# A change to a kernel

A Trainium2 kernel in Tile for eight cores. Each change is traced through the code before it is run; then its result is given, and at the end why.

## The inputs

From the reference program:

~~~python
D_MODEL = 2048
BATCH = 1
SEQ = 512
DEPTH = 1
N_MIXERS = 4
PLE_DIM = 256
EPS = 1e-6
BLOCK = 128
SWA_HEADS = 32
SWA_KV_HEADS = 4
SWA_HEAD_DIM = 64
SWA_GROUP = SWA_HEADS // SWA_KV_HEADS
SWA_WIDTH = SWA_HEADS * SWA_HEAD_DIM
SWA_KV_WIDTH = SWA_KV_HEADS * SWA_HEAD_DIM
WINDOW = 128
REL_BUCKETS = 32
REL_MAX_DIST = 128
CONV_WIDTH = D_MODEL
CONV_TAPS = 3
SSM_WIDTH = D_MODEL
SSM_GROUP = 16
SSM_STATE = 64
SSM_GROUPS = SSM_WIDTH // SSM_GROUP
DT_MIN = 1e-3
DT_MAX = 1e-1
FOX_HEADS = 32
FOX_HEAD_DIM = 64
FOX_WIDTH = FOX_HEADS * FOX_HEAD_DIM
kernel_name = 'hybrid_swa_conv_s5_fox_trunk'
~~~

The reference program's inputs, by name, type and shape, before any split over the cores:

~~~text
x: bfloat16 [1, 512, 2048]
p: bfloat16 [1, 1, 512, 256]
norm_g: bfloat16 [1, 2048]
final_g: bfloat16 [2048]
rel_bias: bfloat16 [32, 32]
swa_w_in: bfloat16 [1, 2048, 4608]
swa_w_out: bfloat16 [1, 2048, 2048]
swa_sinks: bfloat16 [1, 32]
conv_w_in: bfloat16 [0, 2048, 8192]
conv_kernel: bfloat16 [0, 3, 2048]
conv_w_out: bfloat16 [0, 2048, 2048]
ssm_w_in: bfloat16 [0, 2048, 4096]
ssm_lam_re: bfloat16 [0, 128, 64]
ssm_lam_im: bfloat16 [0, 128, 64]
ssm_log_dt: bfloat16 [0, 128]
ssm_b_re: bfloat16 [0, 128, 64, 16]
ssm_b_im: bfloat16 [0, 128, 64, 16]
ssm_c_re: bfloat16 [0, 128, 16, 64]
ssm_c_im: bfloat16 [0, 128, 16, 64]
ssm_d: bfloat16 [0, 2048]
ssm_w_glu: bfloat16 [0, 2048, 4096]
ssm_b_glu: bfloat16 [0, 4096]
ssm_w_out: bfloat16 [0, 2048, 2048]
fox_w_in: bfloat16 [0, 2048, 8192]
fox_w_fg: bfloat16 [0, 2048, 32]
fox_b_fg: bfloat16 [0, 32]
fox_w_out: bfloat16 [0, 2048, 2048]
ple_proj: bfloat16 [1, 256, 2048]
ple_norm: bfloat16 [1, 2048]
ple_gate: bfloat16 [1, 2048, 2048]
~~~

## The kernel

This version passes the check below. Parts that the changes do not touch are left out, as marked.

~~~python
import numpy as np
import concourse.bass as bass
from concourse import mybir
BF = mybir.dt.bfloat16
FP = mybir.dt.float32
HF = mybir.dt.float16
AF = mybir.ActivationFunctionType
ALU = mybir.AluOpType
AX = mybir.AxisListType
EPS = 1e-6
NEG = -1.0e30
GROUPS = [list(range(8))]
def input_shard_spec():
    return {}
def _bucket_onehot():
# ... lines 16 to 23 left out
    oh = np.zeros((33, 384), np.float32)
    for i in range(384):
        dist = 255 - i
        if 0 <= dist <= 127:
            oh[bucket[dist], i] = 1.0
        else:
            oh[32, i] = NEG
    return oh.astype(ml_dtypes.bfloat16)
class _Plan:
    HOP = 0.2
    SAME = {"PE": 0.0, "DVE": 0.07, "ACT": 0.1, "POOL": 0.1, "DMA": 0.0}
# ... lines 35 to 38 left out
        self.slots = {tag: [[0.0, f"{tag}{i}"] for i in range(n)] for tag, n in slots.items()}
        self.tag_of = {}
        self.users = {}
        self.H = {}
    def op(self, eng, dur, fn, r=(), w=(), new=None, prio=0.0, lat=0.0, at=0.0):
        r = r.split() if isinstance(r, str) else list(r)
        w = w.split() if isinstance(w, str) else list(w)
        o = dict(eng=eng, dur=dur, fn=fn, prio=prio, lat=lat, at=at, deps=set(), new={}, uses=[], n=len(self.ops))
        if new:
            for part in new.split():
                key, tag = part.split(":")
                self.tag_of[key] = tag
                o["new"][key] = tag
                if key not in w:
                    w.append(key)
        for k in r:
            assert k in self.lastw, k
            o["deps"].add(self.lastw[k])
            self.readers.setdefault(k, []).append(o["n"])
        for k in w:
            if k in self.lastw:
                o["deps"].add(self.lastw[k])
            for q in self.readers.get(k, []):
                if q != o["n"]:
                    o["deps"].add(q)
            self.lastw[k] = o["n"]
            self.readers[k] = []
        for k in set(r) | set(w):
            if k in self.tag_of:
                o["uses"].append(k)
                self.users.setdefault(k, set()).add(o["n"])
        self.ops.append(o)
    def run(self, alloc):
# ... lines 72 to 75 left out
        while pend:
            best = {}
            for o in pend.values():
                if any(d not in end for d in o["deps"]):
                    continue
                ok, t = True, max(free.get(o["eng"], 0.0), o["at"])
# ... lines 82 to 85 left out
                for k, tag in o["new"].items():
# ... lines 87 to 92 left out
                if ok:
                    best.setdefault(o["eng"], []).append((t, o["prio"], o["n"]))
            assert best, "planner deadlock"
            picks = []
            for e, c in best.items():
                t0 = min(c)[0]
                t, p, n = min((x for x in c if x[0] <= t0 + 0.06), key=lambda x: (x[1], x[2]))
                picks.append((t, n))
            t, n = min(picks)
            o = pend.pop(n)
            for k, tag in o["new"].items():
                s = min((s for s in self.slots[tag]), key=lambda s: s[0])
                self.slots[tag].remove(s)
                slot_of[k] = s
                self.H[k] = alloc(tag, s[1])
            o["t"] = t
            o["fn"]()
            free[o["eng"]] = t + o["dur"]
            end[n] = t + o["dur"] + o["lat"]
            for k in o["uses"]:
                left[k].discard(n)
                last_use[k] = max(last_use.get(k, 0.0), end[n] + self.HOP)
                if not left[k]:
                    s = slot_of[k]
                    self.slots[self.tag_of[k]].append([last_use[k], s[1]])
        self.makespan = max(end.values())
def kernel(tc, ins, outs):
    nc = tc.nc
    import ml_dtypes
    x = ins["x"][0]
    w_in = ins["swa_w_in"][0]
    w_out = ins["swa_w_out"][0]
    pgate = ins["ple_gate"][0]
    out = outs[0][0]
    onehot_d = nc.inline_tensor(_bucket_onehot(), name="onehot_c")
    pid = nc.sync.partition_id()
    pidp = nc.gpsimd.partition_id()
    kvh = pid // 2
    ET = mybir.EngineType
    with (
        tc.sbuf_pool(name="sb", bufs=1) as sb,
        tc.sbuf_pool(name="wk", bufs=1) as wk,
        tc.tile_pool(name="dr", bufs=1, space=bass.MemoryType.DRAM) as dr,
        tc.psum_pool(name="psA", bufs=1) as psA,
        tc.manual_schedule(engines={ET.PE, ET.DVE, ET.Activation, ET.Pool, ET.SP}),
    ):
        oT = [sb.tile([128, 8, 256], BF, name=f"oT{b}") for b in range(4)]
        xT1 = [sb.tile([128, 8, 129], FP, name=f"xTg{b}") for b in range(4)]
        fin = [sb.tile([128, 8, 129], FP, name=f"fin{b}") for b in range(4)]
        oT = [sb.tile([128, 8, 256], BF, name=f"oT{b}") for b in range(4)]
        xT1 = [sb.tile([128, 8, 129], FP, name=f"xTg{b}") for b in range(4)]
        fin = [sb.tile([128, 8, 129], FP, name=f"fin{b}") for b in range(4)]
        shapes = {
            "ps": ([128, 512], FP),
            "P": ([128, 4, 256], HF),
            "PT": ([128, 2, 4, 128], HF),
            "gs": ([128, 4, 64], FP),
            "og": ([128, 256], BF),
            "snd": ([128, 256], BF),
            "x1b": ([128, 256], BF),
            "snd2": ([128, 129], FP),
            "th": ([128, 256], FP),
            "x2": ([128, 256], FP),
            "snd3": ([128, 129], FP),
# ... lines 157 to 163 stand in the diff
            shape, dt = shapes[tag]
            return (psA if tag == "ps" else wk).tile(shape, dt, name=name)
        def bf(key, n):
            return H[key][:].bitcast(BF)[:, 0:n]
# ... lines 168 to 174 stand in the diff
        wo = [sb.tile([128, 4, 256], BF, name=f"wo{c}") for c in range(4)]
        pg = [sb.tile([128, 4, 256], BF, name=f"pg{c}") for c in range(4)]
        xs = sb.tile([128, 4, 256], BF, name="xs")
        pn = sb.tile([128, 4, 256], BF, name="pn")
        proj = sb.tile([128, 2, 256], BF, name="proj")
# ... lines 180 to 200 stand in the diff
            load(f"wo{c}", wo[c][:], colslice(w_out, c, mine), 256)
        for c in range(4):
            load(f"pg{c}", pg[c][:], colslice(pgate, c, mine), 256)
        identF = sb.tile([128, 128], FP, name="identF")
        identB = sb.tile([128, 128], BF, name="identB")
        identH = sb.tile([128, 128], HF, name="identH")
        flipB = sb.tile([128, 128], BF, name="flipB")
        oh = sb.tile([33, 384], BF, name="oh")
        relb = sb.tile([33, 4], BF, name="relb")
        sink = sb.tile([128, 4], BF, name="sink")
        g3 = sb.tile([128, 256], BF, name="g3")
        gcf = sb.tile([128, 16], FP, name="gcf")
        g2f = sb.tile([128, 16], FP, name="g2f")
        nhalf = sb.tile([128, 4], FP, name="nhalf")
# ... lines 215 to 227 stand in the diff
        qT = [sb.tile([128, 2, 256], HF, name=f"qT{g}") for g in range(2)]
        kT = sb.tile([128, 512], HF, name="kT")
        vT = sb.tile([128, 512], HF, name="vT")
        vc = [sb.tile([128, 64], HF, name=f"vc{b}") for b in range(4)]
        vp = [sb.tile([128, 64], HF, name=f"vp{b}") for b in range(4)]
        sg = [sb.tile([128, 256], FP, name=f"sg{b}") for b in range(4)]
        eh = [sb.tile([128, 256], FP, name=f"eh{b}") for b in range(4)]
        xe = [sb.tile([128, 256], FP, name=f"xe{b}") for b in range(4)]
        pT = sb.tile([128, 2, 512], BF, name="pT")
        junk = sb.tile([128, 512], BF, name="junk")
        negm = [sb.tile([128, 4], FP, name=f"negm{b}") for b in range(4)]
        den = [sb.tile([128, 4], FP, name=f"den{b}") for b in range(4)]
        rden = [sb.tile([128, 4], FP, name=f"rden{b}") for b in range(4)]
        rs = [sb.tile([128, 4], FP, name=f"rs{b}") for b in range(4)]
        V, A, G, T = nc.vector, nc.scalar, nc.gpsimd, nc.tensor
        COL = 0.000515
        def pe(cols, fn, **kw):
            op("PE", cols * COL, fn, **kw)
        def consts():
            def f():
                G.memset(identF[:], 0.0)
                G.affine_select(out=identF[:], in_=identF[:], compare_op=ALU.not_equal, fill=1.0, base=0,
                                pattern=[[-1, 128]], channel_multiplier=1)
            op("POOL", 0.5, f, w="identF", prio=-9)
            def f():
                V.tensor_copy(out=identB[:], in_=identF[:])
            op("DVE", 0.15, f, r="identF", w="identB", prio=-9)
# ... lines 255 to 264 stand in the diff
            def f():
                G.memset(flipB[:], 0.0)
                G.affine_select(out=flipB[:], in_=flipB[:], compare_op=ALU.not_equal, fill=1.0, base=-127,
                                pattern=[[1, 128]], channel_multiplier=1)
            op("POOL", 0.5, f, w="flipB", prio=-6)
            op("POOL", 0.5, lambda: G.dma_start(
                out=sink[:], in_=ins["swa_sinks"][0:1, bass.ds(pidp * 4, 4)].broadcast_to((128, 4))),
               w="sink", lat=3, prio=-6)
            op("POOL", 0.5, lambda: G.dma_start(out=g2row[:], in_=ins["ple_norm"][0].rearrange("(k p) -> k p", p=128)),
               w="g2row", lat=3, prio=-5)
            op("POOL", 0.5, lambda: G.dma_start(
                out=g3[:],
# ... lines 277 to 294 stand in the diff
            op("DVE", 0.08, lambda: V.tensor_copy(out=dst[:], in_=bf(k, 16)), r=k, w=dkey, prio=prio)
        def wscale(c):
            def sc(dst, src, key, d, prio):
                def f():
                    for k in range(4):
                        V.tensor_scalar(out=dst[c][:, k, :], in0=src(k), scalar1=gcf[:, 4 * c + k:4 * c + k + 1],
                                        scalar2=None, op0=ALU.mult)
                op("DVE", d, f, r="gcf", w=key, prio=prio)
# ... lines 303 to 327 stand in the diff
            new = (lambda k: f"{k}{g}:ps") if first else (lambda k: None)
            def fq():
# ... lines 330 to 359 stand in the diff
                for b in range(2):
                    T.matmul(H[f"prb{g}"][:, b * 128:(b + 1) * 128], rr[g][:, b:b + 1].broadcast_to((128, 128)), identF[:],
                             start=True, stop=True)
            pe(1024, f, r=f"rr{g} identF", new=f"prb{g}:ps", prio=pr - 5)
            op("ACT", 0.4, lambda: A.copy(rbc[g][:], H[f"prb{g}"][:, 0:256]), r=f"prb{g}", w=f"rbc{g}", prio=pr - 5)
        def evac(g):
            pr = 3 if g == 0 else 17
            ts = slice(g * 256, g * 256 + 256)
            op("DVE", 0.62, lambda: V.scalar_tensor_tensor(
                out=qT[g][:], in0=H[f"pq{g}"][:].rearrange("p (m t) -> p m t", m=2), scalar=0.125,
                in1=rbc[g][:].unsqueeze(1).broadcast_to((128, 2, 256)), op0=ALU.mult, op1=ALU.mult),
               r=f"pq{g} rbc{g}", w=f"qT{g}", prio=pr)
            for h in range(2):
                hs = slice(64 * h, 64 * h + 64)
                op("DVE", 0.335, lambda hs=hs: V.tensor_tensor(out=kT[hs, ts], in0=H[f"pkv{g}"][0:64, 0:256],
                                                               in1=rbc[g][0:64, :], op=ALU.mult),
                   r=f"pkv{g} rbc{g}", w=f"kT{g}{h}", prio=pr)
            op("DVE", 0.335, lambda: V.tensor_tensor(out=vT[64:128, ts], in0=H[f"pkv{g}"][64:128, 0:256],
                                                     in1=rbc[g][64:128, :], op=ALU.mult),
               r=f"pkv{g} rbc{g}", w=f"vT{g}", prio=pr + 1)
            def f():
                pv = hf(f"pv{g}", 128).rearrange("p (b d) -> p b d", b=2)
                for b in range(2):
                    t0 = (2 * g + b) * 128
                    T.transpose(pv[:, b, :], vT[64:128, t0:t0 + 128], identH[64:128, 64:128])
            pe(200, f, r=f"vT{g} identH", new=f"pv{g}:ps", prio=pr + 1)
            def f():
                pv = hf(f"pv{g}", 128).rearrange("p (b d) -> p b d", b=2)
                for b in range(2):
                    V.tensor_copy(out=vc[2 * g + b][:], in_=pv[:, b, :])
                    if 2 * g + b < 3:
                        V.tensor_scalar(out=vp[2 * g + b][:], in0=pv[:, b, :], scalar1=vmask[:], scalar2=None, op0=ALU.mult)
            op("DVE", 0.5, f, r=f"pv{g} vmask", w=f"vv{g}", prio=pr + 1)
            for b in range(2):
                B = 2 * g + b
                gp = lambda b=b: H[f"pg{g}"][:, b * 256:(b + 1) * 256]
                op("ACT", 0.45, lambda B=B, b=b, gp=gp: A.activation(out=sg[B][:], in_=gp(), func=AF.Tanh, scale=rr[g][:, 2 + b:3 + b]),
                   r=f"pg{g} rr{g}", w=f"sg{B}", prio=pr + 3)
                op("DVE", 0.335, lambda B=B, gp=gp: V.scalar_tensor_tensor(out=sg[B][:], in0=sg[B][:], scalar=1.0, in1=gp(),
                                                                           op0=ALU.add, op1=ALU.mult),
                   r=f"pg{g}", w=f"sg{B}", prio=pr + 3)
        def att(b):
            pr = 10 + b
            g, bo = b // 2, b % 2
            t0 = b * 128
            w = 129 if b == 0 else 256
            bt, bk = (bias0, "bias0") if b == 0 else (bias, "bias")
# ... lines 407 to 449 stand in the diff
            op("DVE", 0.2, f, r=[f"den{b}{h}" for h in range(4)] + [f"rr{g}"], w=f"rden{b}", prio=pr + 1)
            op("POOL", 0.62, lambda: G.tensor_tensor(out=H[f"gs{b}"][:], in0=sg[b][:].rearrange("p (h d) -> p h d", h=4),
                                                     in1=rden[b][:].unsqueeze(2).broadcast_to((128, 4, 64)), op=ALU.mult),
               r=f"sg{b} rden{b}", new=f"gs{b}:gs", prio=pr)
            def f():
                O = H[f"O{b}"][:, 0:256].rearrange("p (h d) -> p h d", h=4)
                for h in range(4):
                    if b > 0:
                        T.matmul(O[:, h, :], H[f"PT{b}"][:, 0, h, :], vp[b - 1][:], start=True, stop=False)
                    T.matmul(O[:, h, :], H[f"PT{b}"][:, 1, h, :], vc[b][:], start=b == 0, stop=True)
            pe(256 * len(pts) + 300, f, r=[f"PT{b}j{j}" for j in pts] + [f"PT{b}", f"vv{g}"] + ([f"vv{g-1}"] if b == 2 else []),
               new=f"O{b}:ps", prio=pr)
            op("DVE", 0.335, lambda: V.tensor_tensor(out=H[f"og{b}"][:], in0=H[f"O{b}"][:, 0:256],
                                                     in1=H[f"gs{b}"][:].rearrange("p h d -> p (h d)"), op=ALU.mult),
               r=f"O{b} gs{b}", new=f"og{b}:og", prio=pr)
            def f():
                for i in range(2):
                    T.transpose(bf(f"po{b}", 256)[:, i * 128:(i + 1) * 128], H[f"og{b}"][:, i * 128:(i + 1) * 128], identB[:])
            pe(256, f, r=f"og{b} identB", new=f"po{b}:ps", prio=pr)
            op("DVE", 0.2, lambda: V.tensor_copy(out=H[f"snd{b}"][:], in_=bf(f"po{b}", 256)), r=f"po{b}",
               new=f"snd{b}:snd", prio=pr)
# ... lines 471 to 479 stand in the diff
                def f(c=c):
                    for k in range(4):
                        r, i = 2 * c + k // 2, k % 2
                        T.matmul(H[f"Y{b}"][:, 0:256], oT[b][:, r, i * 128:(i + 1) * 128], wo[c][:, k, :],
# ... lines 484 to 500 stand in the diff
            def f():
                V.tensor_reduce(out=rs[b][:, col:col + 1], in_=src, axis=AX.X, op=ALU.add)
                V.tensor_scalar(out=rs[b][:, col:col + 1], in0=rs[b][:, col:col + 1], scalar1=mul / 2048, scalar2=mul * EPS,
                                op0=ALU.mult, op1=ALU.add)
            op("DVE", 0.3, f, r=skey, w=f"rsa{b}{col}", prio=pr)
            op("POOL", 0.5, lambda: G.tensor_tensor(out=rs[b][:, col + 1:col + 2], in0=rs[b][:, col:col + 1],
                                                    in1=nhalf[:, 0:1], op=ALU.pow),
               r=f"rsa{b}{col} nhalf", w=f"rs{b}{col}", prio=pr)
        def zstage(b):
            pr = 40 + b
            rstd(b, xT1[b][:, :, 128], f"xT1{b}", 4.0, pr, 0)
            for c in range(4):
                def f(c=c):
                    xb = xT1[b][:].bitcast(BF)
                    for k in range(4):
                        r, i = 2 * c + k // 2, k % 2
                        T.matmul(H[f"Z{b}"][:, 0:256], xb[:, r, i * 128:(i + 1) * 128], pgs[c][:, k, :],
                                 start=c == 0 and k == 0, stop=c == 3 and k == 3)
# ... lines 519 to 534 stand in the diff
            op("DVE", 0.7, lambda: V.tensor_scalar(out=H[f"ot{b}"][:], in0=fin[b][:].bitcast(BF)[:, :, 0:256],
                                                   scalar1=rs[b][:, 3:4], scalar2=None, op0=ALU.mult),
# ... lines 537 to 543 stand in the diff
                    for b in range(4):
                        T.transpose(bf(f"pp{k}", 512)[:, b * 128:(b + 1) * 128], pn[:, b, k * 128:(k + 1) * 128], identB[:])
                pe(512, f, r="pn identB", new=f"pp{k}:ps", prio=25)
                op("DVE", 0.35, lambda k=k: V.tensor_copy(out=pT[:, k, :], in_=bf(f"pp{k}", 512)), r=f"pp{k}", w=f"pT{k}", prio=25)
            for b in range(4):
                def f(b=b):
                    for k in range(2):
                        T.matmul(H[f"E{b}"][:, 0:256], pT[:, k, b * 128:(b + 1) * 128], proj[:, k, :], start=k == 0, stop=k == 1)
# ... lines 552 to 572 stand in the diff
            att(0)
# ... lines 574 to 580 stand in the diff
            att(2)
            att(3)
            embed()
            pgscale()
            for b in range(4):
                ystage(b)
            for b in range(4):
                zstage(b)
            for b in range(4):
                final(b)
            pl.run(alloc)
~~~

## The check

Each version is built for the chip and then run in the instruction-level simulator with its race detector on. The run must end, and the outputs must be finite and agree with the reference within bounds. A version can fail by a data race, a semaphore race, a deadlock, NaN or inf, wrong values, a read of memory that it has not written, or a refusal by the build. The simulator fills memory that was never written with NaN and refuses most reads of bytes that still belong to an earlier tile. Tile gives a tile its slot at its first write; tiles of one tag take their slots in the order in which the code first writes them, while other ready work may be reordered; a deadlock over slots is found when the kernel is built.

## Change 1, to the kernel above

~~~diff
--- before.py
+++ after.py
@@ -157,7 +157,7 @@
             "ot": ([128, 8, 256], BF),
         }
         pl = _Plan({"ps": 8, "P": 2, "PT": 2, "gs": 2, "og": 2, "snd": 2, "x1b": 2, "snd2": 2, "th": 2, "x2": 2,
-                    "snd3": 2, "ot": 2})
+                    "snd3": 2, "ot": 4})
         H = pl.H
         op = pl.op
         def alloc(tag, name):
@@ -168,7 +168,7 @@
         def hf(key, n):
             return H[key][:].bitcast(HF)[:, 0:n]
         xsrc = x.rearrange("(b p) f -> p b f", p=128)
-        xn = [[sb.tile([128, 2, 512], BF, name=f"xn{g}{c}") for c in range(4)] for g in range(2)]
+        xn = [sb.tile([128, 2, 512], BF, name=f"xn{c}") for c in range(4)]
         wq = [sb.tile([128, 4, 256], BF, name=f"wq{c}") for c in range(4)]
         wkv = [sb.tile([128, 4, 2, 64], BF, name=f"wkv{c}") for c in range(4)]
         wg = [sb.tile([128, 4, 256], BF, name=f"wg{c}") for c in range(4)]
@@ -180,21 +180,25 @@
         grow = sb.tile([16, 128], BF, name="grow")
         g2row = sb.tile([16, 128], BF, name="g2row")
         def load(key, dst, src, kb):
-            op("DMA", max(kb / 322.0, 0.36), lambda: nc.sync.dma_start(out=dst, in_=src), w=key, lat=1.9, at=1.0)
+            op("DMA", max(kb / 325.0, 0.03), lambda: nc.sync.dma_start(out=dst, in_=src), w=key, lat=0.75, at=1.2)
         def colslice(t, c, sl):
             return t[c * 512:(c + 1) * 512, :].rearrange("(k p) f -> p k f", p=128)[:, :, sl]
         mine = bass.ds(pid * 256, 256)
+        def load_x(c):
+            load(f"xn{c}", xn[c][:], xsrc[:, 0:2, c * 512:(c + 1) * 512], 256)
+        load_x(0)
+        load("grow", grow[:], ins["norm_g"][0].rearrange("(k p) -> k p", p=128), 4)
+        load_x(1)
         for c in range(4):
-            load(f"xn0{c}", xn[0][c][:], xsrc[:, 0:2, c * 512:(c + 1) * 512], 256)
+            load(f"wq{c}", wq[c][:], colslice(w_in, c, mine), 256)
+            load(f"wkv{c}", wkv[c][:, :, 0, :], colslice(w_in, c, bass.ds(2048 + kvh * 64, 64)), 117)
+            load(f"wkv{c}", wkv[c][:, :, 1, :], colslice(w_in, c, bass.ds(2304 + kvh * 64, 64)), 117)
+            load(f"wg{c}", wg[c][:], colslice(w_in, c, bass.ds(2560 + pid * 256, 256)), 256)
             if c == 0:
-                load("grow", grow[:], ins["norm_g"][0].rearrange("(k p) -> k p", p=128), 4)
-            load(f"wq{c}", wq[c][:], colslice(w_in, c, mine), 256)
-            load(f"wkv{c}", wkv[c][:, :, 0, :], colslice(w_in, c, bass.ds(2048 + kvh * 64, 64)), 110)
-            load(f"wkv{c}", wkv[c][:, :, 1, :], colslice(w_in, c, bass.ds(2304 + kvh * 64, 64)), 110)
-            load(f"wg{c}", wg[c][:], colslice(w_in, c, bass.ds(2560 + pid * 256, 256)), 256)
-        for c in range(4):
-            load(f"xn1{c}", xn[1][c][:], xsrc[:, 2:4, c * 512:(c + 1) * 512], 256)
-        load("xs", xs[:], xsrc[:, :, mine], 256)
+                load("xs1", xs[:, 2:4, :], xsrc[:, 2:4, mine], 128)
+            if c < 2:
+                load_x(c + 2)
+        load("xs0", xs[:, 0:2, :], xsrc[:, 0:2, mine], 128)
         load("pn", pn[:], ins["p"][0, 0].rearrange("(b p) f -> p b f", p=128), 256)
         load("proj", proj[:], ins["ple_proj"][0].rearrange("(k p) f -> p k f", p=128)[:, :, mine], 128)
         for c in range(4):
@@ -215,13 +219,19 @@
         vmask = sb.tile([128, 1], FP, name="vmask")
         bias = sb.tile([128, 4, 256], BF, name="bias")
         bias0 = sb.tile([128, 4, 129], BF, name="bias0")
+        hk = sb.tile([128, 4, 256], BF, name="hk")
+        zcol = sb.tile([128, 1], HF, name="zcol")
+        zw = sb.tile([128, 256], BF, name="zw")
         rsb = sb.tile([4, 384], BF, name="rsb")
         wqs = [t[:].bitcast(HF) for t in wq]
         wkvs = [t[:].rearrange("p k a b -> p k (a b)").bitcast(HF) for t in wkv]
         wgs = [t[:].bitcast(HF) for t in wg]
         pgs = [t[:].bitcast(HF) for t in pg]
-        xT = [[sb.tile([128, 4, 256], BF, name=f"xT{g}{c}") for c in range(4)] for g in range(2)]
-        ssq = [sb.tile([128, 2, 4], FP, name=f"ssq{g}") for g in range(2)]
+        xT = [sb.tile([128, 4, 256], BF, name=f"xT{c}") for c in range(4)]
+        xg = sb.tile([128, 8, 258], FP, name="xg")
+        xsnd = sb.tile([128, 258], FP, name="xsnd")
+        xgb = xg[:].bitcast(BF)
+        ssq = sb.tile([128, 2, 4], FP, name="ssq")
         sst = [sb.tile([128, 4], FP, name=f"sst{g}") for g in range(2)]
         rr = [sb.tile([128, 4], FP, name=f"rr{g}") for g in range(2)]
         rbc = [sb.tile([128, 256], FP, name=f"rbc{g}") for g in range(2)]
@@ -255,10 +265,15 @@
             op("DVE", 0.15, lambda: V.tensor_copy(out=identH[:], in_=identF[:]), r="identF", w="identH", prio=-8)
             def f():
                 V.memset(relb[:], 1.0)
+                V.memset(zcol[:], 0.0)
                 V.memset(nhalf[:], -0.5)
                 V.memset(vmask[:], 1.0)
                 V.memset(vmask[0:1, :], 0.0)
-            op("DVE", 0.1, f, w="relb nhalf vmask", prio=-8)
+            op("DVE", 0.1, f, w="relb nhalf vmask zcol", prio=-8)
+            op("DVE", 0.1, lambda: V.memset(zw[:], 0.0), w="zw", prio=-20)
+            for i in range(28):
+                pe(440, lambda: T.matmul(H["warm"][:, 0:256], zw[:, 0:128], zw[:], start=True, stop=True), r="zw",
+                   w="warmk", new="warm:ps" if i == 0 else None, prio=100)
             op("POOL", 0.5, lambda: G.dma_start(out=oh[:], in_=onehot_d[:, :]), w="oh", lat=2.5, prio=-8)
             op("POOL", 0.5, lambda: G.dma_start(out=relb[0:32, :], in_=ins["rel_bias"][:, bass.ds(pidp * 4, 4)]),
                w="relb", lat=2.5, prio=-7)
@@ -277,18 +292,23 @@
                 in_=ins["final_g"].rearrange("(o f) -> o f", o=1)[:, bass.ds(pidp * 256, 256)].broadcast_to((128, 256))),
                w="g3", lat=3, prio=-5)
             pe(384, lambda: T.matmul(H["rps"][0:4, 0:384], relb[:], oh[:], start=True, stop=True),
-               r="relb oh", new="rps:ps", prio=-5)
+               r="relb oh", new="rps:ps", prio=2, at=7.0)
             op("ACT", 0.4, lambda: A.copy(rsb[:], H["rps"][0:4, 0:384]), r="rps", w="rsb", prio=-5)
             rdr = dr.tile([4, 384], BF, name="rdr")
             op("POOL", 0.5, lambda: G.dma_start(out=rdr[:], in_=rsb[:]), r="rsb", w="rdr", lat=4.0, prio=-5)
             rap = rdr[:]
             hank = bass.AP(tensor=rap.tensor, offset=rap.offset, ap=[[1, 128], [384, 4], [1, 256]])
-            op("POOL", 0.8, lambda: G.dma_start(out=bias[:], in_=hank), r="rdr", w="bias", lat=6.0, prio=-5)
+            op("POOL", 0.8, lambda: G.dma_start(out=hk[:], in_=hank), r="rdr", w="hk", lat=6.0, prio=-5)
+            for j in range(2):
+                pe(512, lambda j=j: T.matmul(H[f"bp{j}"][:], flipB[:], hk[:, 2 * j:2 * j + 2, :], start=True, stop=True),
+                   r="flipB hk", new=f"bp{j}:ps", prio=4)
+                op("DVE", 0.6, lambda j=j: V.tensor_copy(out=bias[:, 2 * j:2 * j + 2, :].rearrange("p h w -> p (h w)"), in_=H[f"bp{j}"][:]),
+                   r=f"bp{j}", w=f"biasx{j}", prio=4)
             def f():
                 V.tensor_copy(out=bias[:, :, 0], in_=sink[:])
                 V.tensor_copy(out=bias0[:, :, 0], in_=sink[:])
                 V.tensor_copy(out=bias0[:, :, 1:129], in_=bias[:, :, 128:256])
-            op("DVE", 0.4, f, r="sink", w="bias bias0", prio=5)
+            op("DVE", 0.4, f, r="sink biasx0 biasx1", w="bias bias0", prio=5)
         def gcol(row, rkey, dst, dkey, prio):
             k = "ps_" + dkey
             pe(16, lambda: T.transpose(bf(k, 16), row[:], identB[0:16, 0:16]), r=f"{rkey} identB", new=f"{k}:ps", prio=prio)
@@ -303,25 +323,43 @@
             sc(wqs, lambda k: wq[c][:, k, :], f"wq{c}", 0.8, 0)
             sc(wkvs, lambda k: wkv[c][:, k, :, :].rearrange("p a b -> p (a b)"), f"wkv{c}", 0.66, 0)
             sc(wgs, lambda k: wg[c][:, k, :], f"wg{c}", 0.8, 0)
-        def xtr(g, c):
-            pr = 0 if g == 0 else 19
-            key = f"xtp{g}{c}"
+        def xtr(c):
+            key = f"xtp{c}"
             def f():
                 pt = bf(key, 1024).rearrange("p (k b t) -> p k b t", k=4, b=2)
                 for k in range(4):
                     for b in range(2):
-                        T.transpose(pt[:, k, b, :], xn[g][c][:, b, k * 128:(k + 1) * 128], identB[:])
-            pe(1024, f, r=f"xn{g}{c} identB", new=f"{key}:ps", prio=pr)
+                        T.transpose(pt[:, k, b, :], xn[c][:, b, k * 128:(k + 1) * 128], identB[:])
+            pe(1024, f, r=f"xn{c} identB", new=f"{key}:ps", prio=0)
+            op("ACT", 0.95, lambda: A.copy(xT[c][:].rearrange("p k t -> p (k t)"), bf(key, 1024)), r=key,
+               w=f"xT0{c}", prio=0)
+            for b in range(2):
+                op("ACT", 0.62, lambda b=b: A.activation(out=junk[:], in_=xn[c][:, b, :], func=AF.Square,
+                                                         accum_out=ssq[:, b, c:c + 1]),
+                   r=f"xn{c}", w=f"ssq{b}{c}", prio=1)
+        def xshare():
+            sndb = xsnd[:].bitcast(BF)
+            def f():
+                pt = bf("xsp", 512).rearrange("p (k b t) -> p k b t", k=2, b=2)
+                for k in range(2):
+                    for b in range(2):
+                        T.transpose(pt[:, k, b, :], xs[:, 2 + b, k * 128:(k + 1) * 128], identB[:])
+            pe(512, f, r="xs1 identB", new="xsp:ps", prio=0)
+            op("DVE", 0.35, lambda: V.tensor_copy(out=sndb[:, 0:512], in_=bf("xsp", 512)), r="xsp", w="xsndx", prio=0)
+            for b in range(2):
+                op("ACT", 0.4, lambda b=b: A.activation(out=junk[:, 0:256], in_=xs[:, 2 + b, :], func=AF.Square,
+                                                        accum_out=xsnd[:, 256 + b:257 + b]),
+                   r="xs1", w=f"xsndq{b}", prio=0.5)
+            def f():
+                n = cc.remote_dma_broadcast_einops(xg[:], xsnd[:], remote_sem=sems[12], repeat="R p f -> S p R f")
+                cc.wait_inc(sems[12], n, acquire=[xg[:]])
+            op("POOL", 0.2, f, r="xsndx xsndq0 xsndq1", w="xgt", prio=-3)
+            op("DMA", 3.0, lambda: None, r="xgt", w="xg", lat=0.3, prio=-1)
+        def xk(g, c, k, t):
             if g == 0:
-                op("ACT", 0.95, lambda: A.copy(xT[g][c][:].rearrange("p k t -> p (k t)"), bf(key, 1024)), r=key,
-                   w=f"xT{g}{c}", prio=pr)
-            else:
-                op("DVE", 0.62, lambda: V.tensor_copy(out=xT[g][c][:].rearrange("p k t -> p (k t)"), in_=bf(key, 1024)),
-                   r=key, w=f"xT{g}{c}", prio=pr)
-            for b in range(2):
-                op("ACT", 0.66, lambda b=b: A.activation(out=junk[:], in_=xn[g][c][:, b, :], func=AF.Square,
-                                                         accum_out=ssq[g][:, b, c:c + 1]),
-                   r=f"xn{g}{c}", w=f"ssq{g}{b}{c}", prio=pr + 1)
+                return xT[c][:, k, t]
+            r, i = (4 * c + k) // 2, k % 2
+            return xgb[:, r, i * 256:(i + 1) * 256][:, t]
         def proj_mm(g, c):
             pr = 1 if g == 0 else 20
             first, last = c == 0, c == 3
@@ -330,30 +368,32 @@
                 acc = H[f"pq{g}"][:].rearrange("p (m t) -> p m t", m=2)
                 for k in range(4):
                     for m in range(2):
-                        T.matmul(acc[:, m, :], wqs[c][:, k, m * 128:(m + 1) * 128], xT[g][c][:, k, :],
+                        T.matmul(acc[:, m, :], wqs[c][:, k, m * 128:(m + 1) * 128], xk(g, c, k, slice(0, 256)),
                                  start=first and k == 0 and m == 0, stop=last and k == 3, skip_group_check=True)
             def fk():
                 for k in range(4):
-                    T.matmul(H[f"pkv{g}"][:, 0:256], wkvs[c][:, k, :], xT[g][c][:, k, :], start=first and k == 0,
+                    T.matmul(H[f"pkv{g}"][:, 0:256], wkvs[c][:, k, :], xk(g, c, k, slice(0, 256)), start=first and k == 0,
                              stop=last and k == 3)
             def fg():
                 acc = H[f"pg{g}"][:].rearrange("p (b t) -> p b t", b=2)
                 for k in range(4):
                     for b in range(2):
-                        T.matmul(acc[:, b, :], xT[g][c][:, k, b * 128:(b + 1) * 128], wgs[c][:, k, :],
+                        T.matmul(acc[:, b, :], xk(g, c, k, slice(b * 128, (b + 1) * 128)), wgs[c][:, k, :],
                                  start=first and k == 0 and b == 0, stop=last and k == 3, skip_group_check=True)
-            pe(2048, fq, r=f"wq{c} xT{g}{c}", w=f"pq{g}", new=new("pq"), prio=pr)
-            pe(1024, fk, r=f"wkv{c} xT{g}{c}", w=f"pkv{g}", new=new("pkv"), prio=pr)
-            pe(2048, fg, r=f"wg{c} xT{g}{c}", w=f"pg{g}", new=new("pg"), prio=pr + (0.5 if last else 0))
+            xd = f"xT0{c}" if g == 0 else "xg"
+            pe(2048, fq, r=f"wq{c} {xd}", w=f"pq{g}", new=new("pq"), prio=pr)
+            pe(1024, fk, r=f"wkv{c} {xd}", w=f"pkv{g}", new=new("pkv"), prio=pr)
+            pe(2048, fg, r=f"wg{c} {xd}", w=f"pg{g}", new=new("pg"), prio=pr + (0.5 if last else 0))
         def stat(g):
             pr = 2 if g == 0 else 18
             def f():
-                V.tensor_reduce(out=sst[g][:, 0:2], in_=ssq[g][:], axis=AX.X, op=ALU.add)
+                src = ssq[:] if g == 0 else xg[:, :, 256:258].rearrange("p r b -> p b r")
+                V.tensor_reduce(out=sst[g][:, 0:2], in_=src, axis=AX.X, op=ALU.add)
                 V.tensor_scalar(out=sst[g][:, 2:4], in0=sst[g][:, 0:2], scalar1=4.0 / 2048, scalar2=4 * EPS,
                                 op0=ALU.mult, op1=ALU.add)
                 V.tensor_scalar(out=sst[g][:, 0:2], in0=sst[g][:, 0:2], scalar1=1.0 / 2048, scalar2=EPS,
                                 op0=ALU.mult, op1=ALU.add)
-            op("DVE", 0.35, f, r=[f"ssq{g}{b}{c}" for b in range(2) for c in range(4)], w=f"sst{g}", prio=pr)
+            op("DVE", 0.35, f, r=[f"ssq{b}{c}" for b in range(2) for c in range(4)] if g == 0 else "xg", w=f"sst{g}", prio=pr)
             op("POOL", 0.5, lambda: G.tensor_tensor(out=rr[g][:], in0=sst[g][:], in1=nhalf[:], op=ALU.pow),
                r=f"sst{g} nhalf", w=f"rr{g}", prio=pr)
             def f():
@@ -407,43 +447,41 @@
             kdeps = f"qT{g} kT{g}0 kT{g}1" + (f" kT{g-1}0 kT{g-1}1" if b == 2 else "")
             Sv = lambda t: H[f"S{b}{t}"][:].rearrange("p (i w) -> p i w", i=2)
             def f():
-                for t in range(2):
-                    T.matmul(Sv(t)[:, :, 0:w], flipB[:], bt[:, t::2, :], start=True, stop=False, skip_group_check=True)
-            pe(4 * w, f, r=f"flipB {bk}", new=f"S{b}0:ps S{b}1:ps", prio=pr)
-            def f():
                 for i in range(2):
                     for t in range(2):
-                        T.matmul(Sv(t)[:, i, 1:w], qT[g][64 * t:64 * t + 64, i, bo * 128:bo * 128 + 128],
-                                 kT[64 * t:64 * t + 64, t0 + 129 - w:t0 + 128],
+                        hs = slice(64 * t, 64 * t + 64)
+                        q = qT[g][hs, i, bo * 128:bo * 128 + 128]
+                        T.matmul(Sv(t)[:, i, 0:1], q, zcol[hs, :], start=i == 0, stop=False, skip_group_check=True)
+                        T.matmul(Sv(t)[:, i, 1:w], q, kT[hs, t0 + 129 - w:t0 + 128],
                                  start=False, stop=True, skip_group_check=True)
-            pe(4 * w + 300, f, r=kdeps, w=f"S{b}0 S{b}1", prio=pr)
-            for t in range(2):
-                op("DVE", 0.6 if b else 0.34, lambda t=t: V.tensor_reduce(out=negm[b][:, 2 * t:2 * t + 2], in_=Sv(t)[:, :, 0:w],
-                                                                          axis=AX.X, op=ALU.max, negate=True),
-                   r=f"S{b}{t}", w=f"negm{b}{t}", prio=pr)
-            for t in range(2):
-                for i in range(2):
-                    h = 2 * i + t
-                    op("ACT", 0.58 if b else 0.48, lambda t=t, i=i, h=h: A.activation(
-                        out=H[f"P{b}"][:, h, 0:w], in_=Sv(t)[:, i, 0:w], func=AF.Exp,
-                        bias=negm[b][:, 2 * t + i:2 * t + i + 1], accum_out=den[b][:, h:h + 1]),
-                       r=f"S{b}{t} negm{b}{t}", w=f"P{b}h{h} den{b}{h}" + ("" if h == 0 else f" P{b}"),
-                       new=f"P{b}:P" if h == 0 else None, prio=pr)
+            pe(4 * w + 200, f, r=kdeps + " zcol", new=f"S{b}0:ps S{b}1:ps", prio=pr)
+            for h in (0, 1, 2, 3):
+                t, i = h % 2, h // 2
+                op("DVE", 0.36 if b else 0.24, lambda t=t, i=i, h=h: V.tensor_tensor_reduce(
+                    out=Sv(t)[:, i, 0:w], in0=Sv(t)[:, i, 0:w], in1=bt[:, h, :], scale=-1.0, scalar=3.0e38,
+                    op0=ALU.add, op1=ALU.min, accum_out=negm[b][:, h:h + 1]),
+                   r=f"S{b}{t} {bk}", w=f"negm{b}{h} Sb{b}{h}", prio=pr)
+            for h in (0, 1, 2, 3):
+                t, i = h % 2, h // 2
+                op("ACT", 0.45 if b else 0.38, lambda t=t, i=i, h=h: A.activation(
+                    out=H[f"P{b}"][:, h, 0:w], in_=Sv(t)[:, i, 0:w], func=AF.Exp, scale=-1.0,
+                    bias=negm[b][:, h:h + 1], accum_out=den[b][:, h:h + 1]),
+                   r=f"S{b}{t} Sb{b}{h} negm{b}{h}" + ("" if h == 0 else f" P{b}"), w=f"P{b}h{h} den{b}{h}",
+                   new=f"P{b}:P" if h == 0 else None, prio=pr)
             pts = (1,) if b == 0 else (0, 1)
             def f():
                 pt = hf(f"pt{b}", 1024).rearrange("p (j h q) -> p j h q", j=2, h=4)
                 for j in pts:
                     for h in range(4):
                         T.transpose(pt[:, j, h, :], H[f"P{b}"][:, h, w - 256 + j * 128:w - 128 + j * 128], identH[:])
-            pe(512 * len(pts), f, r=[f"P{b}h{h}" for h in range(4)] + [f"P{b}", "identH"], new=f"pt{b}:ps", prio=pr)
+            pe(512 * len(pts), f, r=[f"P{b}h{h}" for h in range(4)] + [f"P{b}", "identH"], new=f"pt{b}:ps PT{b}:PT", prio=pr)
             for j in pts:
                 src = lambda j=j: hf(f"pt{b}", 1024)[:, j * 512:(j + 1) * 512]
                 dst = lambda j=j: H[f"PT{b}"][:, j].rearrange("p h q -> p (h q)")
-                nw = f"PT{b}:PT" if j == pts[0] else None
                 if j == 0:
-                    op("DVE", 0.35, lambda s=src, d=dst: V.tensor_copy(out=d(), in_=s()), r=f"pt{b}", w=f"PT{b}j{j} PT{b}", new=nw, prio=pr)
+                    op("DVE", 0.35, lambda s=src, d=dst: V.tensor_copy(out=d(), in_=s()), r=f"pt{b} PT{b}", w=f"PT{b}j{j}", prio=pr)
                 else:
-                    op("ACT", 0.55, lambda s=src, d=dst: A.copy(d(), s()), r=f"pt{b}", w=f"PT{b}j{j}" + (f" PT{b}" if nw else ""), new=nw, prio=pr)
+                    op("ACT", 0.55, lambda s=src, d=dst: A.copy(d(), s()), r=f"pt{b} PT{b}", w=f"PT{b}j{j}", prio=pr)
             def f():
                 V.reciprocal(out=rden[b][:], in_=den[b][:])
                 V.tensor_scalar(out=rden[b][:], in0=rden[b][:], scalar1=rr[g][:, 2 + bo:3 + bo], scalar2=None, op0=ALU.mult)
@@ -471,9 +509,10 @@
             bcast(oT[b], f"oT{b}", f"snd{b}", b, pr)
         def bcast(dst, dkey, skey, i, pr):
             def f():
-                n = cc.remote_dma_broadcast_einops(dst[:], H[skey][:], remote_sem=sems[i], repeat="R p f -> S p R f")
+                n = cc.remote_dma_broadcast_einops(dst[:], H[skey.split()[0]][:], remote_sem=sems[i], repeat="R p f -> S p R f")
                 cc.wait_inc(sems[i], n, acquire=[dst[:]])
-            op("POOL", 0.1, f, r=skey, w=dkey, prio=pr - 0.5, lat=2.6)
+            op("POOL", 0.1, f, r=skey, w=dkey + "t", prio=pr - 0.5)
+            op("DMA", 1.47, lambda: None, r=dkey + "t", w=dkey, lat=0.15, prio=-1)
         def ystage(b):
             pr = 30 + b
             for c in range(4):
@@ -484,17 +523,17 @@
                                  start=c == 0 and k == 0, stop=c == 3 and k == 3)
                 pe(1024, f, r=f"oT{b} wo{c}", w=f"Y{b}", new=f"Y{b}:ps" if c == 0 else None, prio=pr)
             op("DVE", 0.335, lambda: V.tensor_tensor(out=H[f"x1b{b}"][:], in0=H[f"Y{b}"][:, 0:256], in1=xs[:, b, :], op=ALU.add),
-               r=f"Y{b} xs", new=f"x1b{b}:x1b", prio=pr - 20)
+               r=f"Y{b} xs{b // 2}", new=f"x1b{b}:x1b snd2{b}:snd2", prio=pr - 20)
             op("ACT", 0.45, lambda: A.activation(out=junk[:, 0:256], in_=H[f"x1b{b}"][:], func=AF.Square,
                                                  accum_out=H[f"snd2{b}"][:, 128:129]),
-               r=f"x1b{b}", new=f"snd2{b}:snd2", w=f"snd2q{b}", prio=pr - 20)
+               r=f"x1b{b} snd2{b}", w=f"snd2q{b}", prio=pr - 20)
             def f():
                 for i in range(2):
                     T.transpose(bf(f"x1p{b}", 256)[:, i * 128:(i + 1) * 128], H[f"x1b{b}"][:, i * 128:(i + 1) * 128], identB[:])
             pe(256, f, r=f"x1b{b} identB", new=f"x1p{b}:ps", prio=pr - 20)
             op("DVE", 0.2, lambda: V.tensor_copy(out=H[f"snd2{b}"][:].bitcast(BF)[:, 0:256], in_=bf(f"x1p{b}", 256)),
-               r=f"x1p{b}", w=f"snd2{b}", prio=pr - 20)
-            bcast(xT1[b], f"xT1{b}", f"snd2{b}", 4 + b, pr - 20)
+               r=f"x1p{b} snd2{b}", w=f"snd2x{b}", prio=pr - 20)
+            bcast(xT1[b], f"xT1{b}", f"snd2{b} snd2q{b} snd2x{b}", 4 + b, pr - 20)
             op("DVE", 0.335, lambda: V.tensor_tensor(out=xe[b][:], in0=H[f"Y{b}"][:, 0:256], in1=xe[b][:], op=ALU.add),
                r=f"Y{b}", w=f"xe{b}", prio=pr + 10)
         def rstd(b, src, skey, mul, pr, col):
@@ -519,16 +558,16 @@
                 pe(1024, f, r=f"xT1{b} pg{c}", w=f"Z{b}", new=f"Z{b}:ps" if c == 0 else None, prio=pr)
             op("ACT", 0.45, lambda: A.activation(out=H[f"th{b}"][:], in_=H[f"Z{b}"][:, 0:256], func=AF.Tanh, scale=rs[b][:, 1:2]),
                r=f"Z{b} rs{b}0", new=f"th{b}:th", prio=pr)
-            op("DVE", 0.2, lambda: V.tensor_tensor(out=H[f"x2{b}"][:], in0=H[f"th{b}"][:], in1=eh[b][:], op=ALU.mult),
-               r=f"th{b} eh{b}", new=f"x2{b}:x2", prio=pr)
-            op("DVE", 0.2, lambda: V.tensor_tensor(out=H[f"x2{b}"][:], in0=H[f"x2{b}"][:], in1=xe[b][:], op=ALU.add),
+            op("DVE", 0.335, lambda: V.tensor_tensor(out=H[f"x2{b}"][:], in0=H[f"th{b}"][:], in1=eh[b][:], op=ALU.mult),
+               r=f"th{b} eh{b}", new=f"x2{b}:x2 snd3{b}:snd3", prio=pr)
+            op("DVE", 0.335, lambda: V.tensor_tensor(out=H[f"x2{b}"][:], in0=H[f"x2{b}"][:], in1=xe[b][:], op=ALU.add),
                r=f"xe{b}", w=f"x2{b}", prio=pr)
             op("ACT", 0.45, lambda: A.activation(out=junk[:, 256:512], in_=H[f"x2{b}"][:], func=AF.Square,
                                                  accum_out=H[f"snd3{b}"][:, 128:129]),
-               r=f"x2{b}", new=f"snd3{b}:snd3", w=f"snd3q{b}", prio=pr)
-            op("DVE", 0.2, lambda: V.tensor_tensor(out=H[f"snd3{b}"][:].bitcast(BF)[:, 0:256], in0=H[f"x2{b}"][:], in1=g3[:], op=ALU.mult),
-               r=f"x2{b} g3", w=f"snd3{b}", prio=pr)
-            bcast(fin[b], f"fin{b}", f"snd3{b}", 8 + b, pr)
+               r=f"x2{b} snd3{b}", w=f"snd3q{b}", prio=pr)
+            op("DVE", 0.335, lambda: V.tensor_tensor(out=H[f"snd3{b}"][:].bitcast(BF)[:, 0:256], in0=H[f"x2{b}"][:], in1=g3[:], op=ALU.mult),
+               r=f"x2{b} g3 snd3{b}", w=f"snd3x{b}", prio=pr)
+            bcast(fin[b], f"fin{b}", f"snd3{b} snd3q{b} snd3x{b}", 8 + b, pr)
         def final(b):
             pr = 50 + b
             rstd(b, fin[b][:, :, 128], f"fin{b}", 1.0, pr, 2)
@@ -537,7 +576,7 @@
                r=f"fin{b} rs{b}2", new=f"ot{b}:ot", prio=pr)
             op("DMA", 1.6, lambda: nc.sync.dma_start(out=out[b * 128:(b + 1) * 128, :],
                                                      in_=H[f"ot{b}"][:].rearrange("p r f -> p (r f)")),
-               r=f"ot{b}", lat=2.0)
+               r=f"ot{b}", lat=1.0)
         def embed():
             for k in range(2):
                 def f(k=k):
@@ -552,21 +591,23 @@
                 pe(512, f, r="pT0 pT1 proj", new=f"E{b}:ps", prio=25)
                 op("ACT", 0.4, lambda b=b: A.mul(eh[b][:], H[f"E{b}"][:, 0:256], 0.5), r=f"E{b}", w=f"eh{b}", prio=25)
                 op("POOL", 0.68, lambda b=b: G.tensor_tensor(out=xe[b][:], in0=eh[b][:], in1=xs[:, b, :], op=ALU.add),
-                   r=f"eh{b} xs", w=f"xe{b}", prio=25)
+                   r=f"eh{b} xs{b // 2}", w=f"xe{b}", prio=25)
         def pgscale():
             for c in range(4):
                 for k in range(4):
                     op("DVE", 0.2, lambda c=c, k=k: V.tensor_scalar(
                         out=pgs[c][:, k, :], in0=pg[c][:, k, :], scalar1=g2f[:, 4 * c + k:4 * c + k + 1],
                         scalar2=None, op0=ALU.mult), r="g2f", w=f"pg{c}", prio=28)
-        shared = [t[:] for t in oT + xT1 + fin]
-        with tc.collective(replica_groups=GROUPS, shared_outs=shared, sems=12) as cc:
+        shared = [t[:] for t in oT + xT1 + fin + [xg]]
+        with tc.collective(replica_groups=GROUPS, shared_outs=shared, sems=13) as cc:
             sems = cc.sems
             consts()
             gcol(grow, "grow", gcf, "gcf", 0)
             for c in range(4):
-                xtr(0, c)
+                xtr(c)
                 wscale(c)
+                if c == 0:
+                    xshare()
                 proj_mm(0, c)
             stat(0)
             evac(0)
@@ -574,7 +615,6 @@
             att(1)
             gcol(g2row, "g2row", g2f, "g2f", 24)
             for c in range(4):
-                xtr(1, c)
                 proj_mm(1, c)
             stat(1)
             evac(1)
~~~

### Trace

1. The diff in order.
 - `_Plan` slots: tag `ot` goes from 2 to 4.
 - `xn` loses its second group; `load` gets new cost figures; the load order changes; `xs` is loaded in halves under keys `xs1` and `xs0`.
 - New tiles `hk`, `zcol`, `zw`, `xg` [128,8,258] fp32 and `xsnd`; `xT` and `ssq` shrink to one group.
 - `consts`: memsets of `zcol` and `zw`, 28 matmuls into `H["warm"]` (tag `ps`), `rps` delayed to 7.0, bias built through `hk` and `bp0`/`bp1`.
 - `xtr`, `xshare`, `xk`, `proj_mm`, `stat`: the second token half arrives by broadcast into `xg` on `sems[12]`.
 - `att`: bias added by `tensor_tensor_reduce` in PSUM; `PT` allocated at the transposes.
 - `bcast`, `ystage`, `zstage`: keys split, `snd2`/`snd3` allocated earlier.
 - `shared` gains `xg`, with 13 semaphores.

2. Space. Per partition, removed: four `xn` (8192 B), four `xT` (8192 B) and a little `ssq`. Added: `xg` 8256, `xsnd` 1032, `hk` 2048, `zw` 512, `zcol` 2, and two `ot` at 4096 each, 8192. Growth is below 4 KiB; the whole total is not formed here.

3. Shared x. Does `xk` address what `xshare` sent? The sender writes `p (k b t)` with k=2, b=2, t=128, so local block k lies at bf16 columns k*256 to k*256+255. For c=0,k=0: r=0,i=0. For c=1,k=3: feature block 7, r=3,i=1, columns 256:512. For c=3,k=3: r=7,i=1. Each matches `mine = bass.ds(pid * 256, 256)`. The two sums occupy fp32 columns 256 and 257, which are bf16 columns 512 to 515, past the data. `stat(1)` reduces over r and covers all 2048 features. The wait is `cc.wait_inc(sems[12], n, acquire=[xg[:]])`, and `sems=13` makes index 12 legal. This closes.

4. `xs` halves. `xs1` writes blocks 2 and 3, `xs0` blocks 0 and 1. Readers in `ystage` and `embed` use `xs{b // 2}`: b=0 and 1 give `xs0`, b=2 and 3 give `xs1`; `xshare` reads blocks 2 and 3 under `xs1`. Both keys are loaded before any reader is declared.

5. Bias. `hk` takes the old Hankel read, whose last element is 127+255=382 within a row of 384. `flipB` flips partitions, which formerly happened inside the score matmul. The sink column is the same on every partition, so writing it after the flip is sound. `r="sink biasx0 biasx1"` orders it. The output `bp` holds 512 fp32, one bank.

6. Scores. For t=0: the zcol matmul at i=0 has `start=i == 0`, clearing the bank's bits; columns 1:w then overwrite. At i=1 column 256 finds its bit clear and overwrites with zero. t=1 uses another bank, which keeps these two row tiles apart. The reduction forms -(S+bias) with its minimum, and `scale=-1.0` in the Exp gives S+bias-max. One input is in PSUM and one in SBUF, and the output is fp32. The Trainium skill warns of two PSUM inputs, which is not the case here.

7. Does the DVE update of head 2 collide with the Exp of head 0, both in bank `S{b}0`? The tile framework serializes two engines on one bank within a tensor, so there is a stall and no collision.

8. `PT`, `snd2`, `snd3`. Each is allocated at an op that does not write it, but every later writer reads that key (`r=f"pt{b} PT{b}"`, `r=f"x1b{b} snd2{b}"`), so `uses` holds the slot until the last user. `bcast` lists all three keys of `snd2`. This closes.

9. Warm matmuls:
 `pe(440, lambda: T.matmul(H["warm"][:, 0:256], zw[:, 0:128], zw[:], ...), r="zw", w="warmk", new="warm:ps" if i == 0 else None, prio=100)`.
 Which ops does the planner count as users of `warm`? In `op`, uses come from `for k in set(r) | set(w): if k in self.tag_of`. For i=0, `new` appends `warm` to w, so op i=0 is a user. For i=1 to 27, r is `zw` and w is `warmk`; neither is in `tag_of`. So `users["warm"]` has one member, while 28 matmuls write the tile. In contrast, `Y`, `Z` and `pq` repeat the tagged key in `w`.

10. What follows in `run`? After i=0, `left[k].discard(n)` leaves the set empty and the slot is appended to `self.slots["ps"]`. With 440*0.000515=0.227 µs and a start near 0.3, its time is about 0.73. The other seven `ps` slots stand at 0.0 and go first, since `min(... key=lambda s: s[0])` picks the earliest.

11. Are all 28 matmuls emitted before that slot is taken again? They need 28*0.227=6.3 µs of idle PE time. DMA begins at 1.2: x0 ends at 1.99 and is usable about 2.9; x1 about 3.7; wq0 about 4.5, scaled by 5.5.
 - From 0.3 to 2.9: about 11 warm matmuls.
 - `xtp0` and `xtp1` take 0.53 each; the gaps until 5.5 give about 6 more, so roughly 17.
 - From 5.5 the PE has `pq0` (1.05), `xsp` (0.26), `pkv0` (0.53), then `xtp2`, `rps`.
 Allocations: `xtp0`, `ps_gcf`, `xtp1`, `pq0`, `xsp`, `pkv0` and one of `xtp2`/`rps` make seven. The eighth, near 7 to 8 µs, takes the slot with time 0.73, ahead of slots freed near 4 µs. About ten warm matmuls are still pending. Small errors in the estimate do not recover ten matmuls.

12. Do hidden lines rescue this? Some lines of `run` are left out, but the printed release lines use only `o["uses"]`, and `alloc` returns a new tile under the slot's name from a pool with `bufs=1`.

13. Consequence. The new tile's first write is a PE instruction (`pg0`, `xtp2` or `rps`), as are all first writes to `ps` tiles. It must wait for the release of the `warm` tile in that slot. The release depends on all accessors of `warm`, including matmuls emitted later. Those are on the PE too, behind the new tile's first write in the manually fixed order, and MATMULs run in program order by the Trainium skill's tensor engine page. The earlier PE instruction waits on a later one of the same queue: a cycle. It is found at build.

14. Alternatives. If the slot were not guarded, warm matmuls would overwrite another tile's bank with zeros, giving wrong values. The slot rule (taken at first write, after release) meets the cycle first.

15. Weighing. Shared x, bias, scores and split keys trace clean. The one fault is the key `warmk` in place of `warm`, which frees a `ps` slot that is taken again while about ten writes to its tile remain to be emitted. The forecast is a slot deadlock at build time.

Verdict before the run: it deadlocks (chance of passing: 10 in 100).

### Result

The version deadlocked.

~~~text
concourse.bass_interp.DeadlockException: Deadlock detected!
Tile ps0_363 (needed by I-364, InstMatmult from kernel.py::375) is waiting for a slot of tag 'ps0' (without tag= or offset=, a tile's tag is its name) of pool 'psA' (bufs=1); all of that tag's slots are held by ps0_251.
If the tiles on a line above must be live at the same time, raise bufs= for their tag or give some of them another tag.
Core 0, ins I-365, InstMatmult from kernel.py::375 deadlocked waiting for instruction I-364, InstMatmult from kernel.py::375 to start in instruction I-365
Core 0, ins I-366, InstMatmult from kernel.py::375 deadlocked waiting for instruction I-365, InstMatmult from kernel.py::375 to start in instruction I-366
Core 0, ins I-375, InstMatmult from kernel.py::314 deadlocked waiting for instruction I-367, InstMatmult from kernel.py::375 to start in instruction I-375
Core 0, ins I-376, InstMatmult from kernel.py::275 deadlocked waiting for instruction I-375, InstMatmult from kernel.py::314 to start in instruction I-376
Core 0, ins I-378, InstMatmult from kernel.py::275 deadlocked waiting for instruction I-376, InstMatmult from kernel.py::275 to start in instruction I-378
Core 0, ins I-379, InstMatmult from kernel.py::275 deadlocked waiting for instruction I-378, InstMatmult from kernel.py::275 to start in instruction I-379
Core 0, ins I-380, InstTensorCopy from kernel.py::315 deadlocked waiting for instruction I-375, InstMatmult from kernel.py::314 to complete in instruction I-380
Core 0, ins I-381, InstMatmult from kernel.py::371 deadlocked waiting for instruction I-379, InstMatmult from kernel.py::275 to start in instruction I-381
Core 0, ins I-382, InstMatmult from kernel.py::371 deadlocked waiting for instruction I-381, InstMatmult from kernels/tile
~~~

## Trying a fix

Steps 9 to 11 and 13 found this fault. Tile `ps0_363`, needed by I-364 at line 375, is that of `pkv0`; `ps0_251` is the `warm` tile, since line 275 issues I-376, I-378 and I-379 behind I-364. Every warm matmul must declare `warm`; no other printed place shares the slip.

~~~diff
--- before.py
+++ after.py
@@ -274,5 +274,5 @@
             for i in range(28):
                 pe(440, lambda: T.matmul(H["warm"][:, 0:256], zw[:, 0:128], zw[:], start=True, stop=True), r="zw",
-                   w="warmk", new="warm:ps" if i == 0 else None, prio=100)
+                   w="warm", new="warm:ps" if i == 0 else None, prio=100)
             op("POOL", 0.5, lambda: G.dma_start(out=oh[:], in_=onehot_d[:, :]), w="oh", lat=2.5, prio=-8)
             op("POOL", 0.5, lambda: G.dma_start(out=relb[0:32, :], in_=ins["rel_bias"][:, bass.ds(pidp * 4, 4)]),
~~~

With `w="warm"` all 28 operations are users of the tile, so the planner returns its slot only after the last one is emitted. The other operations keep seven `ps` slots meanwhile, and a warm matmul needs no new slot, so it can always proceed. No space is added. The remaining risk is a fault hidden by the deadlock, most likely in `tensor_tensor_reduce` in place or in the new broadcast; both trace clean. Chance of passing: 82 in 100.

The patched version passed the check.

The run confirms that naming `warm` in all 28 operations removes the slot deadlock, and that it hid no second fault that the check can find; the patched version was not run on a chip. The patch cures the fault and gives up no part of the change. "Every warm matmul must declare `warm`" is too strong: one op ordered after them all could hold the slot. "a warm matmul needs no new slot" is false of the first, which allocates `warm:ps`.

## Why change 1 failed

The deciding rule joins two sources. In the code, `run` returns a slot after the last op recorded in `uses` (the lines that fill `left` from `users` are left out, and the run with the patch agrees with this reading); in the message, `bufs=1` makes the next tile wait for the old one's release. Before the change there was no warm-up tile, and the printed multi-op `ps` accumulations, such as `Y`, `Z` and `pq`, repeat the tagged key in `w`.

On a chip. The build stops while the instructions are being ordered, so no program exists and nothing reaches a chip.

The trace in hindsight. Steps 9 to 11 and 13 decided it, and their core holds: one recorded user, 28 writers, and the in-order PE queue closing the cycle. At least two details are false. Step 11 counts `pkv0` among the seven earlier takers, and step 13 names the new tile's first write "(`pg0`, `xtp2` or `rps`)"; the message shows a `pkv` matmul as the one that needs the slot. Step 11 rests on time estimates, and its "About ten" pending is unconfirmed; the message shows three warm matmuls behind that one. Step 2's growth recounts to 3626 B before padding and stands. The patched version retains the shared x, bias, score and split-key code of steps 3 to 8, so the check accepts those too.

To carry over. Where a planner frees a slot after the last op recorded as using a tile's key, check that every op touching the tile names that key, or that an op ordered after all of them does; a loop that allocates only on its first trip and uses another key on the rest fails this unless such a later op exists.
